# A change to a kernel

A Trainium2 kernel in Tile for eight cores. Each change is traced through the code before it is run; then its result is given, and at the end why.

## The inputs

From the reference program:

~~~python
D_MODEL = 2048
BATCH = 1
SEQ = 512
DEPTH = 1
CHUNK = 64
D_MIX = D_MODEL
SB_HEADS = 8
SB_HEAD_DIM = 128
SB_WIDTH = SB_HEADS * SB_HEAD_DIM
SB_BLOCK = 128
SG_GROUPS = 8
SG_WIDTH = D_MIX - SB_WIDTH
SG_GROUP_DIM = SG_WIDTH // SG_GROUPS
SG_BLOCK = 128
IN_WIDTH = 3 * SB_WIDTH + 2 * SG_WIDTH
PEER_HEADS = 8
PEER_N_KEYS = 128
PEER_N_EXPERTS = PEER_N_KEYS * PEER_N_KEYS
PEER_KEY_DIM = 128
PEER_TOPK = 16
PEER_TOKEN_BLOCK = 128
RMS_EPS = 1e-6
kernel_name = 'hybrid_stickbreak_gmlp_peer'
_drawn_inputs = setup_float32
def setup_float32(seed: int = 0) -> dict:
    key = jax.random.key(0)
    ks = jax.random.split(key, 16)
    f32 = jnp.float32
    nrm = lambda k, shape, scale: jax.random.normal(k, shape, f32) * scale
    gain = lambda k, shape: 1.0 + 0.02 * jax.random.normal(k, shape, f32)
    return {
        'x': jax.random.normal(ks[0], (BATCH, SEQ, D_MODEL), f32),
        'norm_mix': gain(ks[1], (DEPTH, D_MODEL)),
        'w_in': nrm(ks[2], (DEPTH, D_MODEL, IN_WIDTH), D_MODEL ** -0.5),
        'q_norm': gain(ks[3], (DEPTH, SB_HEAD_DIM)),
        'k_norm': gain(ks[4], (DEPTH, SB_HEAD_DIM)),
        'sg_norm': gain(ks[5], (DEPTH, SG_GROUPS, SG_GROUP_DIM)),
        'sg_w': nrm(ks[6], (DEPTH, SG_GROUPS, SG_BLOCK, SG_BLOCK), SG_BLOCK ** -0.5),
        'sg_b': 1.0 + 0.1 * jax.random.normal(ks[7], (DEPTH, SG_GROUPS, SG_BLOCK), f32),
        'out_norm_sb': gain(ks[8], (DEPTH, SB_WIDTH)),
        'out_norm_sg': gain(ks[9], (DEPTH, SG_WIDTH)),
        'w_out': nrm(ks[10], (DEPTH, D_MIX, D_MODEL), D_MIX ** -0.5),
        'norm_ffn': gain(ks[11], (DEPTH, D_MODEL)),
        'peer_w_query': nrm(ks[12], (DEPTH, D_MODEL, PEER_HEADS * 2 * PEER_KEY_DIM), D_MODEL ** -0.5),
        'peer_sub_keys': nrm(ks[13], (DEPTH, 2, PEER_N_KEYS, PEER_KEY_DIM), PEER_KEY_DIM ** -0.5),
        'peer_u': nrm(ks[14], (DEPTH, PEER_N_EXPERTS, D_MODEL), D_MODEL ** -0.5),
        'peer_v': nrm(ks[15], (DEPTH, PEER_N_EXPERTS, D_MODEL), PEER_HEADS ** -0.5),
    }
def setup_float32(seed=0):
    import zlib
    import numpy as np
    out = dict(_drawn_inputs(seed))
    spreads = {}
    factors = {'q_norm': 5.451,
     'k_norm': 5.368,
     'sg_norm': 4.2,
     'out_norm_sb': 3.449,
     'out_norm_sg': 3.451,
     'norm_ffn': 3.034}
    for name, (base, spread) in spreads.items():
        noise = np.random.default_rng([zlib.crc32(name.encode()), seed]).standard_normal(out[name].shape)
        drawn = base * np.exp(spread * noise) if base else spread * noise
        out[name] = __import__('jax').numpy.asarray(drawn.astype(out[name].dtype))
    for name, factor in factors.items():
        out[name] = (out[name] * factor).astype(out[name].dtype)
    return out
def setup_inputs():
    return {k: jnp.asarray(v).astype(jnp.bfloat16) for k, v in setup_float32(0).items()}
~~~

## The kernel

This version passes the check below. Parts that the changes do not touch are left out, as marked.

~~~python
from contextlib import ExitStack
import concourse.bass as bass
from concourse import mybir
from concourse.masks import make_identity
BF = mybir.dt.bfloat16
F32 = mybir.dt.float32
U32 = mybir.dt.uint32
AF = mybir.ActivationFunctionType
ALU = mybir.AluOpType
AX = mybir.AxisListType
GROUPS = [list(range(8))]
EPS = 1e-6
NEG = -3.0e38
KB = 1024
ET = mybir.EngineType
def input_shard_spec():
    s = ("core_a", "core_b", "hbm")
    return {
        "peer_w_query": (None, None, s),
        "peer_u": (None, s, None),
        "peer_v": (None, s, None),
        "sg_w": (None, s, None, None),
        "sg_b": (None, s, None),
        "sg_norm": (None, s, None),
        "out_norm_sb": (None, s),
        "out_norm_sg": (None, s),
    }
def kernel(tc, ins, outs):
    nc = tc.nc
    out = outs[0]
    with ExitStack() as es:
        const = es.enter_context(tc.sbuf_pool(name="const", bufs=1))
        uvp = es.enter_context(tc.sbuf_pool(name="uvp", bufs=1))
        ph = es.enter_context(tc.sbuf_pool(name="ph", bufs=1))
# ... lines 35 to 39 left out
        def big(name):
            return psb.tile([128, 512], F32, name=name, tag="big")
        def tpb(name):
            return pst.tile([128, 1024], BF, name=name, tag="tp")
        def tpf(name):
            return pst.tile([128, 512], F32, name=name, tag="tp")
        def utp(name):
            return psu.tile([128, 1024], BF, name=name, tag="utp")
        def sm(shape, name, dt=F32):
            return small.tile(shape, dt, name=name, tag=name)
        xt = [ph.tile([128, 4, 512], BF, name=f"x{c}", offset=c * 4 * KB) for c in range(4)]
        prow = const.tile([16, 128], BF, name="prow")
        gbf = const.tile([128, 5], BF, name="gbf")
# ... lines 53 to 55 left out
        for c in range(4):
            w_c = ph.tile([128, 4, 640], BF, name=f"win{c}", offset=40 * KB + c * 5 * KB)
            win.append(w_c)
        def load_w(c, s):
            src = wn[0, c * 512:(c + 1) * 512, bass.ds(pid * 128 + s * 1024, 128)]
            nc.sync.dma_start(out=win[c][:, :, s * 128:(s + 1) * 128], in_=src.rearrange("(k p) c -> p k c", p=128))
        def load_x(c, a=0, b=512):
            nc.sync.dma_start(out=xt[c][:, :, a:b], in_=ins["x"][0, :, c * 512 + a:c * 512 + b].rearrange("(t p) c -> p t c", p=128))
# ... lines 64 to 72 left out
        def load_gain(i, src):
            nc.sync.dma_start(out=gbf[:, i:i + 1], in_=src.rearrange("(p o) -> p o", o=1))
# ... lines 75 to 77 left out
        bB = const.tile([128, 384], BF, name="bB")
        sgw = const.tile([128, 128], BF, name="sgw")
        skey = const.tile([128, 2, 128], BF, name="skey")
# ... lines 81 to 95 left out
        x_own = const.tile([128, 4, 256], BF, name="x_own")
        pidg = nc.gpsimd.partition_id()
        zsel = const.tile([128, 15], F32, name="zsel")
        warm = const.tile([128, 512], BF, name="warm")
# ... lines 100 to 102 left out
        omask = const.tile([128, 8], F32, name="omask")
        nc.gpsimd.tensor_copy(omask[:], zsel[:, bass.ds(7 - pidg, 8)])
        ident = const.tile([128, 128], BF, name="ident")
        make_identity(nc, ident[:])
        identf = const.tile([128, 128], F32, name="identf")
        make_identity(nc, identf[:])
        ones = const.tile([128, 128], BF, name="ones")
        nc.gpsimd.memset(ones[:], 1.0)
        onesf = const.tile([128, 128], F32, name="onesf")
        nc.gpsimd.memset(onesf[:], 1.0)
        negones = const.tile([128, 128], BF, name="negones")
        nc.gpsimd.memset(negones[:], -1.0)
        negtri = const.tile([128, 128], BF, name="negtri")
        nc.gpsimd.affine_select(out=negtri[:], in_=negones[:], pattern=[[-1, 128]], compare_op=ALU.is_ge,
                                fill=0.0, base=0, channel_multiplier=1)
        zeros = const.tile([128, 128], BF, name="zeros")
        nc.gpsimd.memset(zeros[:], 0.0)
        maskneg = const.tile([128, 128], BF, name="maskneg")
        nc.gpsimd.affine_select(out=maskneg[:], in_=zeros[:], pattern=[[1, 128]], compare_op=ALU.is_gt,
                                fill=-30000.0, base=0, channel_multiplier=-1)
        eps = const.tile([128, 1], F32, name="eps")
        nc.gpsimd.memset(eps[:], EPS)
        eps2 = const.tile([128, 1], F32, name="eps2")
        nc.gpsimd.memset(eps2[:], EPS * EPS)
        iota = const.tile([128, 128, 16], BF, name="iota")
        nc.gpsimd.iota(iota[:], pattern=[[1, 128], [0, 16]], base=0, channel_multiplier=0,
                       allow_small_or_imprecise_dtypes=True)
        iota16 = const.tile([128, 16, 64], BF, name="iota16")
        nc.gpsimd.iota(iota16[:], pattern=[[1, 16], [0, 64]], base=0, channel_multiplier=0,
                       allow_small_or_imprecise_dtypes=True)
        nc.scalar.preload_act_table_set("natural_log_exp_and_others")
        def rstd_act(dst, src, scale, bias=eps):
            nc.scalar.activation(dst, src, AF.Ln, scale=scale, bias=bias[:, 0:1])
            nc.scalar.activation(dst, dst, AF.Exp, scale=-0.5)
        def hilo(pay, src, o=512, n=4):
            nc.vector.tensor_copy(pay[:, o:o + n], src)
            nc.vector.tensor_tensor(out=pay[:, o + n:o + 2 * n], in0=src, in1=pay[:, o:o + n], op=ALU.subtract)
        def sumhilo(dst, allv, o=512, n=4):
            v = allv[:, :, o:o + 2 * n].rearrange("p r (h t) -> p t h r", h=2)
            nc.vector.tensor_reduce(out=dst, in_=v, axis=AX.XY, op=ALU.add)
# ... lines 143 to 146 left out
        gmix = const.tile([128, 16], F32, name="gmix")
        for a in range(4):
            nc.gpsimd.tensor_copy(x_own[:, :, a * 64:(a + 1) * 64], xt[a][:, :, bass.ds(pidg * 64, 64)])
        ssx = sm([128, 16], "ssx")
        rsx = sm([128, 4], "rsx")
        junk = ph.tile([128, 512], BF, name="junk", offset=20 * KB)
        junk2 = ph.tile([128, 512], BF, name="junk2", offset=22 * KB)
        hT = ph.tile([128, 16, 512], BF, name="hT", offset=24 * KB)
        qP = big("qP")
        kP = big("kP")
        def xsq(c):
            for t in range(4):
                acc = ssx[:, c * 4 + t:c * 4 + t + 1]
                if t % 2 == 0 or (c, t) == (3, 1):
                    nc.vector.scalar_tensor_tensor(out=junk2[:], in0=xt[c][:, t, :], scalar=1.0, in1=xt[c][:, t, :],
                                                   op0=ALU.mult, op1=ALU.mult, accum_out=acc)
                else:
                    nc.scalar.activation(junk[:], xt[c][:, t, :], AF.Square, accum_out=acc)
        def xtr(c, es=(0, 1)):
            for e in es:
                tp = psb.tile([128, 1024], BF, name=f"xT{c}{e}", tag="big") if c == 1 else utp(f"xT{c}{e}")
# ... lines 168 to 174 left out
                for k in range(2):
                    kt = c * 4 + e * 2 + k
                    if e == 0:
                        nc.vector.tensor_scalar(out=hT[:, kt, :], in0=tp[:, k * 512:(k + 1) * 512],
                                                scalar1=gmix[:, kt:kt + 1], scalar2=None, op0=ALU.mult)
                    else:
                        nc.scalar.activation(hT[:, kt, :], tp[:, k * 512:(k + 1) * 512], AF.Copy,
                                             scale=gmix[:, kt:kt + 1])
        def xmm(c, s_, p):
            for k in range(4):
                kt = c * 4 + k
                nc.tensor.matmul(p[:], win[c][:, k, s_ * 128:(s_ + 1) * 128], hT[:, kt, :], start=kt == 0, stop=kt == 15)
        xsq(0)
        xtr(0)
        xtr(1)
        xsq(1)
        for c in range(4):
            for e in range(2):
                xmm(c, e, (qP, kP)[e])
                if 1 <= 2 * c + e < 5:
                    xi = 2 * c + e + 3
                    xtr(xi // 2, (xi % 2,))
                    if xi % 2:
                        xsq(xi // 2)
        nc.vector.tensor_reduce(out=rsx[:], in_=ssx[:].rearrange("p (c t) -> p t c", c=4), axis=AX.X, op=ALU.add)
        dge = ph.tile([128, 4, 128], BF, name="dge", offset=12 * KB)
        nc.vector.scalar_tensor_tensor(out=dge[:], in0=ident[:].unsqueeze(1).to_broadcast([128, 4, 128]),
                                       scalar=EPS * 128 / 2048, in1=rsx[:].unsqueeze(2).to_broadcast([128, 4, 128]),
                                       op0=ALU.mult, op1=ALU.mult)
        rsr = sm([128, 4], "rsr")
        def uvt(name, slot):
            return uvp.tile([128, 2048], BF, name=name, offset=slot * 4 * KB)
        US = (0, 1, 1, 2, 0, 1, 3, 4, 19, 2, 0, 1, 3, 5, 6, 4)
        UT = (7, 8, 9, 10, 11, 12, 13, 14, 15, 16, 7, 8, 9, 10, 11, 12)
        VT = (19, 17, 18, 2, 0, 1, 13, 14, 3, 5, 6, 4, 15, 16, 7, 8)
        us = [None] * 16
        ut = [None] * 16
        wo = [None, None]
        wq = [None, None]
        def load_u(g, eng=nc.sync):
            us[g] = uvt(f"us{g}", US[g])
            src = ins["peer_u"][0, g * 128:(g + 1) * 128, :].rearrange("(m j) (a f) -> a j m f", m=4, a=4)
            dst = us[g][:].rearrange("p (m f) -> p m f", m=4)
            for a in range(4):
                eng.dma_start(out=dst[a * 32:(a + 1) * 32, :, :], in_=src[a])
        def utrans(*gs):
            for g in gs:
                ut[g] = uvt(f"ut{g}", UT[g])
                nc.vector.transpose(ut[g][:].bitcast(U32).rearrange("p (b m j) -> p b m j", b=8, m=4),
                                    us[g][:].bitcast(U32).rearrange("p (m b u) -> p b m u", m=4, b=8))
        def utv(g, i):
            return ut[g][:].rearrange("p (b e par) -> p b par e", b=8, par=2)[:, i // 2, i % 2, :]
        load_u(0)
        load_u(1)
        for h in (1, 0):
            wo[h] = uvt(f"wo{h}", 6 - h)[:].rearrange("p (k c) -> p k c", k=8)
            for a in range(4):
                nc.sync.dma_start(out=wo[h][:, :, a * 64:(a + 1) * 64],
                                  in_=ins["w_out"][0, h * 1024:(h + 1) * 1024, bass.ds(pid * 64 + a * 512, 64)]
                                  .rearrange("(k p) c -> p k c", p=128))
        wqs = ins["peer_w_query"][0].rearrange("(a h r u q) c -> h a u r (q c)", a=4, h=2, r=4, u=32)
        def load_wq(h, eng=nc.sync):
            wq[h] = uvt(f"wq{h}", 17 + h)[:].rearrange("p (r c) -> p r c", r=4)
            for a in range(4):
                eng.dma_start(out=wq[h][a * 32:(a + 1) * 32, :, :], in_=wqs[h, a])
        load_wq(0)
        def keep_warm(n):
            for _ in range(n):
                wk_ = utp("wk")
                nc.tensor.matmul(wk_[:].bitcast(F32), warm[:, 0:128], warm[:], start=True, stop=True)
        def wcol(kt, s, n=1):
            return win[kt // 4][:, kt % 4, s * 128:(s + n) * 128]
        with tc.sbuf_pool(name="att", bufs=1) as att:
            def projT(s_, name, kts_=range(16), p=None):
                p = p or big(name)
                for kt in kts_:
                    nc.tensor.matmul(p[:], wcol(kt, s_), hT[:, kt, :], start=kt == 0, stop=kt == 15)
                return p
            def projt(s_, name, ts=(0, 1, 2, 3), p=None, kts_=range(16)):
                p = p or big(name)
                for t in ts:
                    for kt in kts_:
                        nc.tensor.matmul(p[:, t * 128:(t + 1) * 128], hT[:, kt, t * 128:(t + 1) * 128], wcol(kt, s_),
                                         start=kt == 0, stop=kt == 15)
                return p
            qsq = att.tile([128, 512], BF, name="qsq")
            ksq = att.tile([128, 512], BF, name="ksq")
            dgv = dge[:].rearrange("p t c -> p (t c)")
            nc.scalar.activation(qsq[:], qP[:], AF.Square)
            nc.vector.tensor_tensor(out=qsq[:], in0=qsq[:], in1=dgv, op=ALU.add)
            rstd_act(rsr[:], rsx[:], 1.0 / 2048)
            nc.scalar.activation(ksq[:], kP[:], AF.Square)
            nc.vector.tensor_tensor(out=ksq[:], in0=ksq[:], in1=dgv, op=ALU.add)
            gqk = const.tile([128, 2], F32, name="gqk")
            nc.vector.tensor_copy(gqk[:], gbf[:, 0:2])
            nc.vector.tensor_scalar(out=gqk[:, 0:1], in0=gqk[:, 0:1], scalar1=128.0 ** -0.5, scalar2=None, op0=ALU.mult)
            qms = tpf("qms")
            kms = psu.tile([128, 512], F32, name="kms", tag="utp")
            gP = projt(4, "gP", (0,), kts_=range(6))
            nc.tensor.matmul(qms[:], ones[:], qsq[:], start=True, stop=True)
            projt(4, "gP", (0,), gP, range(6, 16))
            nc.tensor.matmul(kms[:], ones[:], ksq[:], start=True, stop=True)
            def qk2(qP_, ms, gain, name):
                rs = att.tile([128, 512], F32, name="qkrs", bufs=2)
                rstd_act(rs[:], ms[:], 1.0 / 128, eps2)
                dst = att.tile([128, 512], F32, name=name + "n")
                nc.vector.scalar_tensor_tensor(out=dst[:], in0=qP_[:], scalar=gain, in1=rs[:],
                                               op0=ALU.mult, op1=ALU.mult)
                return dst
            qn = qk2(qP, qms, gqk[:, 0:1], "q")
            kn = qk2(kP, kms, gqk[:, 1:2], "k")
            rbx = ph.tile([128, 512], F32, name="rbx", offset=17 * KB)
            rbxP = tpf("rbxP")
            nc.tensor.matmul(rbxP[:], ones[:], dge[:].rearrange("p t c -> p (t c)"), start=True, stop=True)
            rstd_act(rbx[:], rbxP[:], 1.0 / (EPS * 128))
            projt(4, "gP", (1, 2), gP)
            projt(4, "gP", (3,), gP, range(6))
            z0 = big("z0")
            z13 = big("z13")
            z2 = psu.tile([128, 512], F32, name="z2", tag="utp")
            zv = [z0[:, 0:512], z13[:, 0:384], z2[:, 0:256], z13[:, 384:512]]
            grp = [(z13, 512), (z0, 512), (z2, 256)]
            for j in (2, 3, 1, 0):
                nc.tensor.matmul(zv[j], kn[:, j * 128:(j + 1) * 128].bitcast(mybir.dt.float32r),
                                 qn[:, j * 128:512].bitcast(mybir.dt.float32r), start=j != 1, stop=True,
                                 skip_group_check=j == 1)
                nc.tensor.matmul(zv[j][:, 0:128], ident[:], maskneg[:], start=False, stop=True, skip_group_check=True)
            projt(4, "gP", (3,), gP, range(6, 16))
            sph = [None] * 3
            spl = [None] * 3
            ab = [None] * 3
            def nabs(i):
                z_, n = grp[i]
                ab[i] = ph.tile([128, n], F32, name=f"ab{i}", offset=i * 2 * KB)
                nc.vector.tensor_scalar(out=ab[i][:].bitcast(U32), in0=z_[:, 0:n].bitcast(U32), scalar1=0x7FFFFFFF,
                                        scalar2=None, op0=ALU.bitwise_and)
                nc.scalar.activation(ab[i][:], ab[i][:], AF.Exp, scale=-1.0)
                nc.scalar.activation(ab[i][:], ab[i][:], AF.Ln, bias=1.0)
            def softp(i):
                z_, n = grp[i]
                f = ph.tile([128, n], F32, name=f"sp{i}", offset=6 * KB + i * 2 * KB)
                nc.vector.scalar_tensor_tensor(out=f[:], in0=z_[:, 0:n], scalar=0.0, in1=ab[i][:],
                                               op0=ALU.max, op1=ALU.add)
                sph[i] = att.tile([128, n], BF, name=f"sph{i}")
                spl[i] = att.tile([128, n], BF, name=f"spl{i}")
                nc.vector.tensor_copy(sph[i][:], f[:])
                nc.gpsimd.tensor_tensor(out=spl[i][:], in0=f[:], in1=sph[i][:], op=ALU.subtract)
            for i in (2, 0, 1):
                nabs(i)
            softp(2)
            vgs = ph.tile([128, 4, 128], F32, name="vgs", offset=20 * KB)
            nc.vector.tensor_tensor(out=vgs[:], in0=gP[:].rearrange("p (t c) -> p t c", t=4),
                                    in1=rsr[:].unsqueeze(2).to_broadcast([128, 4, 128]), op=ALU.mult)
            softp(0)
            softp(1)
            vg = att.tile([128, 512], F32, name="vg")
            nc.scalar.activation(vg[:], vgs[:].rearrange("p t c -> p (t c)"), AF.Gelu)
            vP = [None] * 4
            def v_mm(t, kts_=range(16)):
                if kts_[0] == 0:
                    vP[t] = vP[t - 1][:, 128:256] if t % 2 else big(f"vP{t}")[:, 0:256]
                for kt in kts_:
                    nc.tensor.matmul(vP[t][:, 0:128], hT[:, kt, t * 128:(t + 1) * 128], wcol(kt, 2),
                                     start=kt == 0, stop=kt == 15)
            v_mm(0)
            v_mm(1)
            vv = att.tile([128, 512], BF, name="vv")
            def vv_t(t):
                if t < 3:
                    nc.vector.tensor_scalar(out=vv[:, t * 128:(t + 1) * 128], in0=vP[t][:, 0:128],
                                            scalar1=rsr[:, t:t + 1], scalar2=None, op0=ALU.mult)
                    return
                nc.scalar.activation(vv[:, t * 128:(t + 1) * 128], vP[t][:, 0:128], AF.Copy, scale=rsr[:, t:t + 1])
            vv_t(0)
            vv_t(1)
            nc.scalar.preload_act_table_set("natural_log_exp_and_others")
            ssv = sm([128, 4], "ssv")
            vsq = ph.tile([128, 512], F32, name="vsq", offset=22 * KB)
            nc.vector.tensor_tensor(out=vsq[:], in0=vg[:], in1=vg[:], op=ALU.mult)
            nc.vector.tensor_reduce(out=ssv[:], in_=vsq[:].rearrange("p (t c) -> p t c", t=4), axis=AX.X, op=ALU.add)
            rsv = sm([128, 4], "rsv")
            skT = const.tile([128, 2, 128], BF, name="skT")
            def pay_y(src, gain, name, dve=False):
                pay = att.tile([128, 260], BF, name=name + "pay")
                sq = att.tile([128, 256], BF, name=name + "ysq")
                if dve:
                    nc.vector.tensor_tensor(out=sq[:], in0=src, in1=src, op=ALU.mult)
                else:
                    nc.scalar.activation(sq[:], src, AF.Square)
                nc.vector.tensor_scalar(out=pay[:, 0:256], in0=src, scalar1=gain, scalar2=None, op0=ALU.mult)
                return pay, sq
            def ss_mm(sq, name, n=256):
                sp = tpf(name + "ss") if name[-1] == "0" else psu.tile([128, 512], F32, name=name + "ss", tag="utp")
                for t in range(n // 128):
                    nc.tensor.matmul(sp[:, t:t + 1], sq[:, t * 128:(t + 1) * 128], ones[:, 0:1], start=True, stop=True)
                return sp[:, 0:n // 128]
            hv = [[sph[1][:, 0:512], spl[1][:, 0:512]], [sph[0][:, 0:384], spl[0][:, 0:384]],
                  [sph[2][:, 0:256], spl[2][:, 0:256]], [sph[0][:, 384:512], spl[0][:, 384:512]]]
            wj = [None] * 4
            def mass(j):
                n = 512 - 128 * j
                z_ = zv[j]
                for jj in range(3, j, -1):
                    for p in range(2):
                        nc.tensor.matmul(z_[:, 128 * (jj - j):n], negones[:], hv[jj][p], start=False, stop=False,
                                         skip_group_check=True)
                for p in range(2):
                    nc.tensor.matmul(z_[:, 0:n], negtri[:], hv[j][p], start=False, stop=p == 1, skip_group_check=True)
            def weight(j):
                n = 512 - 128 * j
                wj[j] = att.tile([128, n], BF, name=f"w{j}")
                nc.scalar.activation(wj[j][:], zv[j][:, 0:n], AF.Exp)
            gains = const.tile([128, 3], F32, name="gains")
            sgwT = const.tile([128, 128], BF, name="sgwT")
            vb = att.tile([128, 4, 128], BF, name="vb")
            v_mm(2)
            for j in (3, 2, 0, 1):
                if j == 2:
                    v_mm(3, range(6))
                    gp2 = tpb("gp2")
                    nc.tensor.transpose(gp2[:, 128:256], sgw[:], ident[:])
                    nc.tensor.transpose(gp2[:, 256:384], skey[:, 0, :], ident[:])
                    nc.tensor.transpose(gp2[:, 384:512], skey[:, 1, :], ident[:])
                mass(j)
                weight(j)
                if j == 2:
                    vv_t(2)
                    rstd_act(rsv[:], ssv[:], 1.0 / 128)
                    nc.vector.tensor_copy(gains[:], gbf[:, 2:5])
                    nc.vector.tensor_copy(sgwT[:], gp2[:, 128:256])
                    nc.vector.memset(sgwT[64:128, 0:64], 0.0)
                    nc.vector.tensor_copy(skT[:].rearrange("p s n -> p (s n)"), gp2[:, 256:512])
                    nc.vector.tensor_tensor(out=vb[:], in0=vg[:].rearrange("p (t c) -> p t c", t=4),
                                            in1=rsv[:].unsqueeze(2).to_broadcast([128, 4, 128]), op=ALU.mult)
                    utrans(0)
            v_mm(3, range(6, 16))
            vv_t(3)
            mP = psu.tile([128, 512], F32, name="mP", tag="utp")
            for t in range(4):
                nc.tensor.matmul(mP[:, t * 128:(t + 1) * 128], vb[:, t, :], sgwT[:], start=True, stop=True)
            yP = [big(f"yP{h}") for h in range(2)]
            for h in range(2):
                nj = 2 * h + 2
                for j in range(nj):
                    c0 = max(h * 256, j * 128)
                    nc.tensor.matmul(yP[h][:, c0 - h * 256:256], vv[:, j * 128:(j + 1) * 128],
                                     wj[j][:, c0 - j * 128:h * 256 + 256 - j * 128], start=j == 0, stop=j == nj - 1)
            sb = [None, None]
            def pay_sb(h):
                sb[h] = pay_y(yP[h][:, 0:256], gains[:, 1:2], f"sb{h}")
            mix = ph.tile([128, 512], F32, name="mix", offset=20 * KB)
            uP = [None, None]
            us_ = [ph.tile([128, 256], F32, name=f"us{h}", offset=12 * KB + h * KB) for h in range(2)]
            uT = [att.tile([128, 256], BF, name=f"uT{h}") for h in range(2)]
            ysg = [ph.tile([128, 256], F32, name=f"ysg{h}", offset=14 * KB + h * KB) for h in range(2)]
            sg = [None, None]
            def u_mm(h, k0, k1):
                if k0 == 0:
                    uP[h] = big(f"uP{h}")
                for kt in range(k0, k1):
                    nc.tensor.matmul(uP[h][:, 0:256], wcol(kt, 3), hT[:, kt, h * 256:(h + 1) * 256], start=kt == 0, stop=kt == 15)
            def u_sc(h):
                nc.vector.tensor_tensor(out=us_[h][:], in0=uP[h][:, 0:256], in1=rbx[:, h * 256:(h + 1) * 256], op=ALU.mult)
            def u_el(h):
                hs = slice(h * 256, (h + 1) * 256)
                nc.scalar.activation(uT[h][:], us_[h][:], AF.Gelu)
                nc.vector.tensor_tensor(out=ysg[h][:], in0=mix[:, hs], in1=uT[h][:], op=ALU.mult)
                sg[h] = pay_y(ysg[h][:], gains[:, 2:3], f"sg{h}", dve=True)
            def pay_ss(pays, h, name):
                hilo(pays[h][0], ss_mm(pays[h][1], f"{name}{h}"), 256, 2)
            pay_sb(0)
            u_mm(0, 0, 2)
            pay_ss(sb, 0, "sb")
            pay_sb(1)
            nc.scalar.preload_act_table_set("gelu_and_others")
            u_mm(0, 2, 5)
            pay_ss(sb, 1, "sb")
            nc.vector.scalar_tensor_tensor(out=mix[:].rearrange("p (t c) -> p t c", t=4),
                                           in0=mP[:].rearrange("p (t c) -> p t c", t=4), scalar=gains[:, 0:1],
                                           in1=bB[:, 0:128].unsqueeze(1).to_broadcast([128, 4, 128]),
                                           op0=ALU.mult, op1=ALU.add)
            u_mm(0, 5, 16)
            u_sc(0)
            u_el(0)
            u_mm(1, 0, 16)
            u_sc(1)
            pay_ss(sg, 0, "sg")
            u_el(1)
            nc.scalar.preload_act_table_set("natural_log_exp_and_others")
            ysb_all = [ph.tile([128, 8, 260], BF, name=f"sball{h}", offset=60 * KB + h * 4160) for h in range(2)]
            ysg_all = [ph.tile([128, 8, 260], BF, name=f"sgall{h}", offset=69 * KB + h * 4160) for h in range(2)]
            rs_y = sm([128, 8], "rsy")
            rs_sb, rs_sg = rs_y[:, 0:4], rs_y[:, 4:8]
            xG = [None] * 4
            x1t = ph.tile([128, 4, 256], F32, name="x1t", offset=24 * KB)
            x1 = const.tile([128, 4, 256], BF, name="x1")
            ss2 = sm([128, 4], "ss2")
            xP = [None] * 4
            xgs = [None] * 4
            x1f = [None] * 4
            h2p = [None] * 4
            h2pay = [None] * 4
            def sb_mm(t):
                xP[t] = big(f"xP{t}")
                for r in range(8):
                    nc.tensor.matmul(xP[t][:, 0:256], ysb_all[t // 2][:, r, t % 2 * 128:(t % 2 + 1) * 128], wo[0][:, r, :],
                                     start=r == 0, stop=r == 7)
            def sb_el(t):
                nc.vector.scalar_tensor_tensor(out=x1t[:, t, :], in0=xP[t][:, 0:256], scalar=rs_sb[:, t:t + 1],
                                               in1=x_own[:, t, :], op0=ALU.mult, op1=ALU.add)
            def x1_mm(t, hook=None):
                xG[t] = big("xG0")[:, 256:512] if t == 0 else xP[t - 1][:, 256:512]
                for r in range(8):
                    if hook and r == 3:
                        hook()
                    nc.tensor.matmul(xG[t], ysg_all[t // 2][:, r, t % 2 * 128:(t % 2 + 1) * 128], wo[1][:, r, :],
                                     start=r == 0, stop=r == 7)
            def x1_el(t):
                x1f[t] = ph.tile([128, 256], F32, name=f"x1f{t}", offset=28 * KB + t * KB)
                nc.vector.scalar_tensor_tensor(out=x1f[t][:], in0=xG[t], scalar=rs_sg[:, t:t + 1],
                                               in1=x1t[:, t, :], op0=ALU.mult, op1=ALU.add)
                xg = ph.tile([128, 256], BF, name=f"xg{t}", offset=32 * KB + t * 512)
                nc.vector.tensor_tensor(out=xg[:], in0=x1f[t][:], in1=bB[:, 128:384], op=ALU.mult)
                xgs[t] = xg
                jk = ph.tile([128, 256], BF, name=f"jk{t}", offset=34 * KB + t * 512)
                nc.scalar.activation(jk[:], x1f[t][:], AF.Square, accum_out=ss2[:, t:t + 1])
            def x1_tr(t):
                h2p[t] = utp(f"h2p{t}")
                for j in range(2):
                    nc.tensor.transpose(h2p[t][:, j * 128:(j + 1) * 128],
                                        xgs[t][:].rearrange("p (c j) -> p j c", j=2)[:, j, :], ident[:])
            def x1_pay(t):
                pay = ph.tile([128, 258], BF, name=f"h2pay{t}", offset=36 * KB + t * KB)
                nc.scalar.copy(pay[:, 256:257], ss2[:, t:t + 1])
                nc.scalar.activation(pay[:, 257:258], pay[:, 256:257], AF.Identity, scale=-1.0, bias=ss2[:, t:t + 1])
                nc.scalar.copy(pay[:, 0:256], h2p[t][:, 0:256])
                h2pay[t] = pay
            with tc.collective(replica_groups=GROUPS, shared_outs=[y_[:] for y_ in (*ysb_all, *ysg_all)], sems=4) as cc:
                ag = [(ysb_all[0], sb[0][0]), (ysb_all[1], sb[1][0]), (ysg_all[0], sg[0][0]), (ysg_all[1], sg[1][0])]
                inc = []
                for i, ((d, p_), sem) in enumerate(zip(ag, cc.sems)):
                    if i == 3:
                        cc.wait_inc(cc.sems[0], inc[0], acquire=[ysb_all[0][:]])
                        sb_mm(0)
                        sb_mm(1)
                        pay_ss(sg, 1, "sg")
                    inc.append(cc.remote_dma_broadcast_einops(d[:], p_[:], remote_sem=sem, repeat="R p f -> S p R f"))
                for i in range(1, 4):
                    cc.wait_inc(cc.sems[i], inc[i], acquire=[ag[i][0][:]])
            sumhilo(rs_sb[:, 0:2], ysb_all[0], 256, 2)
            sumhilo(rs_sb[:, 2:4], ysb_all[1], 256, 2)
            sumhilo(rs_sg[:, 0:2], ysg_all[0], 256, 2)
            rstd_act(rs_y[:, 0:6], rs_y[:, 0:6], 1.0 / 1024)
            load_wq(1, nc.scalar)
            sb_el(0)
            sb_mm(2)
            x1_mm(0)
            sb_el(1)
            x1_el(0)
            sb_mm(3)
            x1_mm(1, lambda: x1_tr(0))
            x1_pay(0)
            sumhilo(rs_sg[:, 2:4], ysg_all[1], 256, 2)
            rstd_act(rs_sg[:, 2:4], rs_sg[:, 2:4], 1.0 / 1024)
            sb_el(2)
            x1_el(1)
            x1_mm(2)
            x1_mm(3, lambda: x1_tr(1))
            x1_pay(1)
            sb_el(3)
            x1_el(2)
            h2 = [ph.tile([128, 8, 258], BF, name=f"h2{t}", offset=t * 4128) for t in range(4)]
            rs2 = sm([128, 4], "rs2")
            def h2stat(t):
                sumhilo(rs2[:, t:t + 1], h2[t], 256, 1)
                rstd_act(rs2[:, t:t + 1], rs2[:, t:t + 1], 1.0 / 2048)
            qa = [big("qa0"), big("qa1")]
            kts = [(r, j) for r in range(8) for j in range(2)]
            def qmm(t, m, hook=None):
                for i, (r, j) in enumerate(kts):
                    if hook and i == 4:
                        hook()
                    nc.tensor.matmul(qa[m][:, t * 128:(t + 1) * 128], wq[r // 4][:, r % 4, j * 256 + m * 128:j * 256 + (m + 1) * 128],
                                     h2[t][:, r, j * 128:(j + 1) * 128], start=i == 0, stop=i == 15)
# ... lines 559 to 576 left out
        h2s = ph.tile([128, 16, 512], BF, name="h2s", offset=60 * KB)
        with tc.sbuf_pool(name="gb", bufs=1) as gb:
            rb = [None] * 4
            def rb_dg(t):
                dg = gb.tile([128, 128], BF, name=f"rbdg{t}")
                nc.vector.tensor_scalar(out=dg[:], in0=ident[:], scalar1=rs2[:, t:t + 1], scalar2=None, op0=ALU.mult)
                rb[t] = dg
            def rb_mm(t):
                p = psu.tile([128, 512], F32, name=f"rb{t}P", tag="utp")
                nc.tensor.matmul(p[:, 0:128], ones[:], rb[t][:], start=True, stop=True)
                rb[t] = gb.tile([128, 128], BF, name=f"rb{t}")
                nc.vector.tensor_copy(rb[t][:], p[:, 0:128])
            def h2scale(t, eng, r0, r1):
                eng.tensor_tensor(out=h2s[:, 2 * r0:2 * r1, t * 128:(t + 1) * 128].rearrange("p (r j) t -> p r j t", j=2),
                                  in0=h2[t][:, r0:r1, 0:256].rearrange("p r (j t) -> p r j t", j=2),
                                  in1=rb[t][:].unsqueeze(1).unsqueeze(1).to_broadcast([128, r1 - r0, 2, 128]), op=ALU.mult)
            qhi = [ph.tile([128, 512], BF, name=f"qhi{m}", offset=56 * KB + m * KB) for m in range(2)]
            qlo = [ph.tile([128, 512], BF, name=f"qlo{m}", offset=58 * KB + m * KB) for m in range(2)]
            qsq = [ph.tile([128, 512], BF, name=f"qsq{m}", offset=21 * KB + m * KB) for m in range(2)]
            def qsplit(m):
                nc.scalar.copy(qhi[m][:], qa[m][:])
                nc.vector.tensor_tensor(out=qlo[m][:], in0=qa[m][:], in1=qhi[m][:], op=ALU.subtract)
            def h2sc(t):
                r0 = 5
                h2scale(t, nc.gpsimd, r0, 8)
                for a, b in ((0, 2), (2, r0)) if t == 3 else ((0, r0),):
                    h2scale(t, nc.vector, a, b)
# ... lines 604 to 632 left out
            act = ph.tile([128, 16, 512], BF, name="act", offset=24 * KB)
            def ustage(g, hooks=(), fin=True):
                ap_ = big(f"a{g}")
                for i in range(16):
                    for at, fn in hooks:
                        if at == i:
                            fn()
                    nc.tensor.matmul(ap_[:], utv(g, i), h2s[:, i, :], start=i == 0, stop=i == 15)
                if not fin:
                    return ap_
                nc.scalar.activation(act[:, g, :], ap_[:], AF.Gelu)
            sP = [big("s1P"), big("s2P")]
            def score(m):
                for t in range(4):
                    for i, q_ in enumerate((qhi[m], qlo[m])):
                        nc.tensor.matmul(sP[m][:, t * 128:(t + 1) * 128], q_[:, t * 128:(t + 1) * 128], skT[:, m, :],
                                         start=i == 0, stop=i == 1)
            ssqP = tpf("ssqP")
            ssq = sm([128, 4], "ssq")
            def score1():
                score(1)
                for t in range(4):
                    for m in range(2):
                        nc.tensor.matmul(ssqP[:, t:t + 1], qsq[m][:, t * 128:(t + 1) * 128], ones[:, 0:1],
                                         start=m == 0, stop=m == 1)
                nc.scalar.copy(ssq[:], ssqP[:, 0:4])
            a0 = ustage(0, ((4, lambda: score(0)), (8, score1)), False)
            load_u(15)
            nc.scalar.activation(act[:, 0, :], a0[:], AF.Gelu)
            ustage(1)
            sc = sm([128, 4], "sc")
            tv = gb.tile([128, 2, 4, 16], F32, name="tv")
            ti = gb.tile([128, 2, 4, 16], U32, name="ti")
            for m in range(2):
                if m == 1:
                    nc.vector.tensor_tensor(out=sc[:], in0=rs2[:], in1=rs2[:], op=ALU.mult)
                    nc.vector.tensor_tensor(out=sc[:], in0=sc[:], in1=ssq[:, 0:4], op=ALU.mult)
                if m == 0:
                    utrans(2)
# ... lines 672 to 675 left out
                for t in range(4):
                    s_in = sP[m][:, t * 128:(t + 1) * 128]
                    wk = gb.tile([128, 128], F32, name="wk", bufs=2)
# ... lines 679 to 683 left out
            tib = gb.tile([128, 2, 64], BF, name="tib")
            nc.vector.tensor_copy(tib[:], ti[:].rearrange("p m t k -> p m (t k)"))
            cand = ph.tile([128, 4, 16, 16], F32, name="cand", offset=16896)
            nc.vector.tensor_tensor(out=cand[:], in0=tv[:, 0, :, :].unsqueeze(3).to_broadcast([128, 4, 16, 16]),
                                    in1=tv[:, 1, :, :].unsqueeze(2).to_broadcast([128, 4, 16, 16]), op=ALU.add)
            cv = gb.tile([128, 4, 16], F32, name="cv")
            ci = gb.tile([128, 4, 16], U32, name="ci")
            utrans(5)
            for t in range(4):
# ... lines 693 to 695 left out
                wk2 = gb.tile([128, 256], F32, name="wk2", bufs=2)
# ... lines 697 to 703 left out
            trip = gb.tile([128, 4, 3, 16], BF, name="trip")
            gd = gb.tile([128, 4, 16], F32, name="gd")
            nc.vector.tensor_tensor(out=sc[:], in0=sc[:], in1=rs2[:], op=ALU.mult)
            nc.vector.tensor_tensor(out=gd[:], in0=cv[:], in1=cv[:, :, 0:1].to_broadcast([128, 4, 16]), op=ALU.subtract)
            nc.vector.tensor_tensor(out=gd[:], in0=gd[:], in1=sc[:].unsqueeze(2).to_broadcast([128, 4, 16]), op=ALU.mult)
            ustage(5, ((4, lambda: nc.scalar.activation(gd[:], gd[:], AF.Exp)),))
            utrans(7)
# ... lines 711 to 713 left out
            nc.vector.tensor_tensor(out=trip[:, :, 2, :], in0=gd[:],
                                    in1=gz[:].unsqueeze(2).to_broadcast([128, 4, 16]), op=ALU.mult)
            ab2 = gb.tile([128, 2, 64], U32, name="ab2")
            civ = ci[:].rearrange("p t k -> p (t k)")
            nc.vector.tensor_scalar(out=ab2[:, 0, :], in0=civ, scalar1=4, scalar2=None, op0=ALU.logical_shift_right)
            nc.vector.tensor_scalar(out=ab2[:, 1, :], in0=civ, scalar1=15, scalar2=None, op0=ALU.bitwise_and)
            abb = gb.tile([128, 2, 64], BF, name="abb")
            nc.vector.tensor_copy(abb[:], ab2[:])
            for m in range(2):
                if m == 1:
                    utrans(8)
                eq = gb.tile([128, 16, 64], BF, name="eq")
                nc.vector.tensor_tensor(out=eq[:], in0=iota16[:],
                                        in1=abb[:, m, :].unsqueeze(1).to_broadcast([128, 16, 64]), op=ALU.is_equal)
                eqv = eq[:].rearrange("p a (t k) -> p t k a", t=4)
                pr_ = ph.tile([128, 4, 16, 16], BF, name=f"pr{m}", offset=56 * KB + m * 2 * KB)
                nc.vector.tensor_tensor(out=pr_[:], in0=eqv,
                                        in1=tib[:, m, :].rearrange("p (t a) -> p t a", t=4).unsqueeze(2).to_broadcast([128, 4, 16, 16]),
                                        op=ALU.mult)
                with nc.allow_low_precision("integers below 128 are exact in bf16"):
                    nc.vector.tensor_reduce(out=trip[:, :, m, :], in_=pr_[:],
                                            axis=AX.X, op=ALU.add)
            ustage(6)
            src = gb.tile([48, 8, 64], BF, name="src")
            def trs():
                tr = tpb("tr")
                for t in range(4):
                    nc.tensor.transpose(tr[0:48, t * 128:(t + 1) * 128], trip[:, t, :, :].rearrange("p q k -> p (q k)"), ident[:])
                nc.vector.tensor_copy(src[:].rearrange("p s t -> p (s t)"), tr[0:48, 0:512])
# ... lines 743 to 747 left out
            rec = gb.tile([128, 3, 64], BF, name="rec")
# ... lines 749 to 753 left out
            gs = ph.tile([128, 128, 64], BF, name="gs", offset=40 * KB)
            gch = []
            def onehot(c):
                oh2 = gb.tile([128, 128, 16], BF, name="oh2", bufs=2)
                oh1 = gb.tile([128, 128, 16], BF, name="oh1", bufs=2)
                tsl = slice(c * 16, (c + 1) * 16)
                nc.vector.tensor_tensor(out=oh2[:], in0=iota[:],
                                        in1=rec[:, 1, tsl].unsqueeze(1).to_broadcast([128, 128, 16]), op=ALU.is_equal)
                nc.vector.tensor_tensor(out=oh1[:], in0=iota[:],
                                        in1=rec[:, 0, tsl].unsqueeze(1).to_broadcast([128, 128, 16]), op=ALU.is_equal)
                nc.vector.tensor_tensor(out=oh1[:], in0=oh1[:],
                                        in1=rec[:, 2, tsl].unsqueeze(1).to_broadcast([128, 128, 16]), op=ALU.mult)
                def gchunk(b):
                    gp4 = psu.tile([128, 512], F32, name=f"gp{c}{b}", tag="utp")
                    for i in range(4):
                        t = b * 4 + i
                        nc.tensor.matmul(gp4[:, i * 128:(i + 1) * 128], oh2[:, :, t], oh1[:, :, t], start=True, stop=True)
                    t0 = c * 16 + b * 4
                    dst = gs[:, :, t0:t0 + 4].rearrange("p i t -> p t i")
                    srcv = gp4[:].rearrange("p (t i) -> p t i", t=4)
                    nc.scalar.copy(dst, srcv)
                return gchunk
            def hooks(g, *at):
                return [(i0 + 2 * b, lambda b=b: g(b)) for i0 in at for b in range(4)]
# ... lines 778 to 785 left out
            grec = ph.tile([128, 8, 16, 64], BF, name="grec", offset=0)
# ... lines 787 to 799 left out
            for g in range(16):
                nc.vector.tensor_tensor(out=act[:, g, :].rearrange("p (r t) -> p r t", r=8),
                                        in0=act[:, g, :].rearrange("p (r t) -> p r t", r=8),
                                        in1=grec[:, :, g, :], op=ALU.mult)
            def comm(a2a=(), gather=(), store=True):
                todo = [(rcv, part, dict(rearrange="R p S f -> S p R f")) for part, *_, rcv in a2a]
                todo = [(o, oc, dict(repeat="R p f -> S p R f")) for _, oc, o in gather] + todo
                with tc.collective(replica_groups=GROUPS, shared_outs=[d[:] for d, _, _ in todo], sems=len(todo)) as cc:
                    inc = [cc.remote_dma_broadcast_einops(d[:], s_[:], remote_sem=sem, **kw)
                           for (d, s_, kw), sem in zip(todo, cc.sems)]
                    for (d, _, _), sem, i in zip(todo, cc.sems, inc):
                        cc.wait_inc(sem, i, acquire=[d[:]])
                for (part, t, c0, c1, base, rcv), oc, orow in gather if store else ():
                    nc.sync.dma_start(out=out[0, t * 128:(t + 1) * 128, c0:c1], in_=orow[:].rearrange("p s f -> p (s f)"))
            def reduce(pc):
                part, t, c0, c1, base, rcv = pc
                w = (c1 - c0) // 8
                oc = ph.tile([128, w], BF, name=f"oc{t}{c0}", offset=56 * KB + t * 512 if not c0 else 53 * KB + (c0 - 1024) // 2)
                with nc.allow_low_precision("summed in fp32, rounded once"):
                    nc.vector.tensor_reduce(out=oc[:], in_=rcv[:].rearrange("p r f -> p f r"), axis=AX.X, op=ALU.add)
                if t == 3 and c0:
                    return pc, oc
                return pc, oc, ph.tile([128, 8, w], BF, name=f"orow{t}{c0}", offset=40 * KB + base)
            def rcv_of(t, c0, c1):
                return ph.tile([128, 8, (c1 - c0) // 8], BF, name=f"rcv{t}{c0}", offset=8 * KB + (t % 2) * 4 * KB + c0 * 2)
            def resid(t, a, n):
                xr = gb.tile([128, 8, 64], BF, name="xr", bufs=4)
                b = a
                while b < a + n:
                    q, r0 = b // 512, b % 512 // 64
                    nr = min(8 - r0, (a + n - b) // 64)
                    i = (b - a) // 64
                    nc.vector.tensor_tensor(out=xr[:, i:i + nr, :], op=ALU.mult,
                                            in0=x1[:, t, q * 64:q * 64 + 64].unsqueeze(1).to_broadcast([128, nr, 64]),
                                            in1=omask[:, r0:r0 + nr].unsqueeze(2).to_broadcast([128, nr, 64]))
                    b += nr * 64
                return xr
            def piece(t, c0, c1, hook=None, rcv=None, xrs=None):
                w = (c1 - c0) // 8
                base = (t % 2) * 4 * KB + c0 * 2
                part = ph.tile([128, 8, w], BF, name=f"part{t}{c0}", offset=base)
# ... lines 841 to 868 left out
            rows = [ph.tile([128, c1 - c0], BF, name=f"orow3{c0}", offset=44 * KB + c0 * 2)
                    for c0, c1 in (*cols[:2], (1792, 2048))]
            orow = [r_[:, 0:c1 - c0].rearrange("p (s f) -> p s f", s=8) for r_, (c0, c1) in zip(rows, cols)]
            rcv4 = ph.tile([128, 8, 64], BF, name="rcv4", offset=50 * KB)
            xrs = [resid(3, c0, c1 - c0) for c0, c1 in (*cols[1:], (1984, 2048))]
            with tc.collective(replica_groups=GROUPS, shared_outs=[*(d[:] for d in (r0[2], *rcvs, rcv4)), *orow], sems=8) as cc:
                def a2a(i, p):
                    return cc.remote_dma_broadcast_einops(rcvs[i][:], p[0][:], remote_sem=cc.sems[i], rearrange="R p S f -> S p R f")
                def ag(i, oc):
                    return cc.remote_dma_broadcast_einops(orow[i], oc[:], remote_sem=cc.sems[3 + i], repeat="R p f -> S p R f")
# ... lines 879 to 895 left out
                oc = ph.tile([128, 48], BF, name="oc3p", offset=53 * KB + 192)
# ... lines 897 to 910 left out
~~~

## The check

Each version is built for the chip and then run in the instruction-level simulator with its race detector on. The run must end, and the outputs must be finite and agree with the reference within bounds. A version can fail by a data race, a semaphore race, a deadlock, NaN or inf, wrong values, a read of memory that it has not written, or a refusal by the build. The simulator fills memory that was never written with NaN and refuses most reads of bytes that still belong to an earlier tile. Tile gives a tile its slot at its first write; tiles of one tag take their slots in the order in which the code first writes them, while other ready work may be reordered; a deadlock over slots is found when the kernel is built.

## Change 1, to the kernel above

~~~diff
--- before.py
+++ after.py
@@ -321,10 +321,10 @@
                 nc.gpsimd.tensor_tensor(out=spl[i][:], in0=f[:], in1=sph[i][:], op=ALU.subtract)
             for i in (2, 0, 1):
                 nabs(i)
+            vgs = ph.tile([128, 4, 128], F32, name="vgs", offset=20 * KB)
+            nc.gpsimd.tensor_tensor(out=vgs[:], in0=gP[:].rearrange("p (t c) -> p t c", t=4),
+                                    in1=rsr[:].unsqueeze(2).to_broadcast([128, 4, 128]), op=ALU.mult)
             softp(2)
-            vgs = ph.tile([128, 4, 128], F32, name="vgs", offset=20 * KB)
-            nc.vector.tensor_tensor(out=vgs[:], in0=gP[:].rearrange("p (t c) -> p t c", t=4),
-                                    in1=rsr[:].unsqueeze(2).to_broadcast([128, 4, 128]), op=ALU.mult)
             softp(0)
             softp(1)
             vg = att.tile([128, 512], F32, name="vg")
@@ -388,9 +388,11 @@
             sgwT = const.tile([128, 128], BF, name="sgwT")
             vb = att.tile([128, 4, 128], BF, name="vb")
             v_mm(2)
+            v_mm(3, range(6))
             for j in (3, 2, 0, 1):
+                if j == 0:
+                    v_mm(3, range(6, 10))
                 if j == 2:
-                    v_mm(3, range(6))
                     gp2 = tpb("gp2")
                     nc.tensor.transpose(gp2[:, 128:256], sgw[:], ident[:])
                     nc.tensor.transpose(gp2[:, 256:384], skey[:, 0, :], ident[:])
@@ -407,7 +409,7 @@
                     nc.vector.tensor_tensor(out=vb[:], in0=vg[:].rearrange("p (t c) -> p t c", t=4),
                                             in1=rsv[:].unsqueeze(2).to_broadcast([128, 4, 128]), op=ALU.mult)
                     utrans(0)
-            v_mm(3, range(6, 16))
+            v_mm(3, range(10, 16))
             vv_t(3)
             mP = psu.tile([128, 512], F32, name="mP", tag="utp")
             for t in range(4):
~~~

### Trace

1. The diff, in order.
 - Hunk 1: the `vgs` tile (`ph`, offset 20 KB, [128, 4, 128] F32, 2 KB per partition) and its multiply move ahead of `softp(2)`. The engine changes from `nc.vector` to `nc.gpsimd`. Inputs are `gP[:]` and `rsr[:]`.
 - Hunk 2: `v_mm(3, range(6))` moves from the `j == 2` trip to before the loop, and `v_mm(3, range(6, 10))` is added at `j == 0`.
 - Hunk 3: the tail becomes `v_mm(3, range(10, 16))`.

2. Hunk 1, memory of each operand. `gP = projt(4, "gP", (0,), kts_=range(6))` takes the default `p = p or big(name)`, and `big` is `psb.tile([128, 512], F32, name=name, tag="big")`. The line that creates `psb` is left out. Its memory shows from use: `projt` passes `p[:, t * 128:(t + 1) * 128]` as the output of `nc.tensor.matmul`. The Trainium skill's PSUM page states that matmul can write PSUM only, so `gP` lies in PSUM: 512 fp32 values, one 2 KiB bank.

3. Is that operand legal for the new engine? The new line is `nc.gpsimd.tensor_tensor(out=vgs[:], in0=gP[:].rearrange(...), in1=rsr[:]...)`. The rearrange changes only the view, so `in0` is still in that bank. The PSUM page says GpSimd has no PSUM read or write port, and that any GpSimd op with a PSUM operand fails the back end's verifier with "GPSIMD Instructions cannot access PSUM". The call names the engine explicitly; it is not `nc.any`, so no engine choice can move it to VectorE. The neighbouring GpSimd `tensor_tensor` in `softp` reads `f` (a `ph` tile) and `sph[i]` (an `att` tile), both from SBUF pools, and so does not share the problem. This operand is illegal on every schedule.

4. Do the other operands of that line hold? `rsr` is an `sm` tile [128, 4], written by `rstd_act(rsr[:], rsx[:], 1.0 / 2048)` before this point. `vgs` covers bytes 20 to 22 KB, where `junk` stood; `rbx` covers 17 to 19 KB and `ab2` ends at 5 KB, so no new overlap appears there. `gP` receives its last columns from `projt(4, "gP", (3,), gP, range(6, 16))`, written before `nabs`, so the data would be complete under Tile's dependency. The later `vg` Gelu still reads `vgs` after its write. Ordering and initialisation are sound; only the engine is at fault.

5. Hunk 2, is every contraction tile of `vP[3]` issued once? `v_mm(3, range(6))` has `kts_[0] == 0`, so it binds `vP[3] = vP[2][:, 128:256]` after `v_mm(2)` has bound `vP[2] = big("vP2")[:, 0:256]`. It issues kt 0 to 5 with `start` at 0. Trip j = 3 and trip j = 2 add none, trip j = 0 issues 6, 7, 8, 9, trip j = 1 none, and the tail issues 10 to 15 with `stop` at 15. That is 6 + 4 + 6 = 16, each once.

6. Could the start flag at kt 0 damage the group in columns 0 to 127 of the same bank? `v_mm(2)` has issued all sixteen of its matmuls before then, and TensorE matmuls complete in program order. The start clears written bits, not data, so the `vP[2]` values stay for `vv_t(2)`. Between kt 5 and kt 10 the matmuls go to `gp2` and the `zv` tiles, which are other live tiles and so other banks. The bits of `vP[3]` therefore remain set and the sums accumulate.

7. Could `vv_t(2)` meet the added matmuls in one bank? It reads `vP[2]` on VectorE during trip j = 2, while kt 6 to 9 write columns 128 to 255 of that bank in trip j = 0. Tile serializes two engines on one bank of one tensor, so the read finishes first. No new tile or tag is claimed: only the first write of `vP2`'s bank matters and it keeps its place in the order of `big`. The hunk closes at that serialization.

8. Weighing. The split of `v_mm(3)` computes the same sum in the same bank. The moved multiply gives GpSimd a PSUM input, which is certain, independent of scheduling, and caught before any simulated result exists. The forecast is a refusal at build, ahead of any numerical effect.

Verdict before the run: the build refuses it (chance of passing: 2 in 100).

### Result

The version was refused by the build.

~~~text
ValueError: I-522 (InstTensorTensor): ins[0], tensor 'gP_416', is in PSUM, which the Pool engine (nc.gpsimd) cannot read or write, and the compiler refuses it. Issue this instruction on nc.vector or nc.scalar, or give it a tensor in SBUF
~~~

## Why change 1 failed

Another version passed the same check. Against the failing version:

~~~diff
--- before.py
+++ after.py
@@ -321,14 +321,13 @@
                 nc.gpsimd.tensor_tensor(out=spl[i][:], in0=f[:], in1=sph[i][:], op=ALU.subtract)
             for i in (2, 0, 1):
                 nabs(i)
-            vgs = ph.tile([128, 4, 128], F32, name="vgs", offset=20 * KB)
-            nc.gpsimd.tensor_tensor(out=vgs[:], in0=gP[:].rearrange("p (t c) -> p t c", t=4),
-                                    in1=rsr[:].unsqueeze(2).to_broadcast([128, 4, 128]), op=ALU.mult)
             softp(2)
             softp(0)
             softp(1)
             vg = att.tile([128, 512], F32, name="vg")
-            nc.scalar.activation(vg[:], vgs[:].rearrange("p t c -> p (t c)"), AF.Gelu)
+            for t in range(4):
+                nc.scalar.activation(vg[:, t * 128:(t + 1) * 128], gP[:, t * 128:(t + 1) * 128], AF.Gelu,
+                                     scale=rsr[:, t:t + 1])
             vP = [None] * 4
             def v_mm(t, kts_=range(16)):
                 if kts_[0] == 0:
~~~

The fault is the engine on the moved multiply: `nc.gpsimd.tensor_tensor(out=vgs[:], in0=gP[:].rearrange("p (t c) -> p t c", t=4), ...)`. `gP` comes from `big`, and `projt` uses it as a matmul output; TensorE writes only PSUM, so `in0` lies in a PSUM bank. The rearrange changes the view, not the memory.

The deciding rule stands in the Trainium skill's PSUM page (GpSimd can neither read nor write PSUM) and again in the message, which names `ins[0]`, tensor `gP_416`, of I-522. The check looks at operand and engine alone, so no schedule or value matters and the build stops there.

In the kernel before the change the same multiply ran on `nc.vector`, which may read PSUM; that engine choice protected it.

The repair deletes the `vgs` tile and the Pool multiply. In their place, four `nc.scalar.activation(..., AF.Gelu, scale=rsr[:, t:t + 1])` calls read `gP` directly. ScalarE may read PSUM, and func(scale * in) with the per-partition `rsr` column gives the Gelu of the same product for each t. This cures the fault rather than silencing the check.

On a chip. The build refuses this version, so no program exists and nothing reaches a chip.

The trace in hindsight. The forecast was right. Step 3 decided it, on step 2's finding that `gP` is in PSUM. Step 2 inferred this from the matmul output because the line creating `psb` is left out; the message confirms it.

Step 4 is false in "20 to 22 KB, where `junk` stood": `junk` is 512 bf16, 1 KB, so it held only 20 to 21 KB; `vgs` is 512 fp32, 2 KB. The verdict does not depend on it.

The count in step 5 holds: 6 + 4 + 6 = 16, each kt once. The passing version keeps the `v_mm(3)` split unchanged, so its pass settles steps 5 to 7 for the simulator. The Pool multiply's ordering in step 4 was not run.

To carry over. When a change moves an instruction to `nc.gpsimd`, trace each operand back to the pool that made it: a tile that matmuls write is in PSUM, which GpSimd cannot read or write, whatever view is taken of it.
